# A change to a kernel

A Trainium2 kernel in Tile for eight cores. Each change is traced through the code before it is run; then its result is given, and at the end why.

## The reference

~~~python
import math, functools
import jax, jax.numpy as jnp
from jax import lax
import numpy as np
D_MODEL = 2048
BATCH = 1
SEQ = 256
DEPTH = 2
N_META = 16
N_MIXERS = 2
N_SC_LAYERS = (DEPTH + 1) // 2
N_GDN_LAYERS = DEPTH // 2
SC_WIDTH = 3
GDN_NK = 16
GDN_NV = 32
GDN_DK = 128
GDN_DV = 128
GDN_QK_DIM = GDN_NK * GDN_DK
GDN_V_DIM = GDN_NV * GDN_DV
GDN_CONV_DIM = 2 * GDN_QK_DIM + GDN_V_DIM
GDN_PROJ_DIM = GDN_CONV_DIM + GDN_V_DIM + 2 * GDN_NV
GDN_CONV_WIDTH = 4
CHUNK = 64
D_FF = ((math.ceil(8 * D_MODEL / 3) + 255) // 256) * 256
NORM_EPS = 1e-6
L2_EPS = 1e-6
kernel_name = "hybrid_shortconv_gdn_meta"
def rmsnorm(x, w):
    xf = x.astype(jnp.float32)
    y = xf * lax.rsqrt(jnp.mean(xf * xf, axis=-1, keepdims=True) + NORM_EPS)
    return (y * w.astype(jnp.float32)).astype(x.dtype)
def l2norm(x):
    return x * lax.rsqrt(jnp.sum(x * x, axis=-1, keepdims=True) + L2_EPS)
def causal_depthwise_conv(u, w):
    width = w.shape[0]
    length = u.shape[1]
    up = jnp.pad(u, ((0, 0), (width - 1, 0), (0, 0)))
    return sum(w[j] * up[:, j:j + length] for j in range(width))
def short_conv_mixer(h, w_in, conv_w, w_out):
    b_gate, c_gate, u = jnp.split(h @ w_in, 3, axis=-1)
    y = b_gate * causal_depthwise_conv(c_gate * u, conv_w)
    return y @ w_out
def chunked_gated_delta_rule(q, k, v, g, beta):
    bsz, length, nh, dk = q.shape
    dv = v.shape[-1]
    pad_front = (-N_META) % CHUNK
    pad_back = (-(length + pad_front)) % CHUNK
    n = (length + pad_front + pad_back) // CHUNK
    def prep(t):
        t = jnp.pad(t, [(0, 0), (pad_front, pad_back)] + [(0, 0)] * (t.ndim - 2))
        t = t.reshape((bsz, n, CHUNK) + t.shape[2:])
        return jnp.moveaxis(t, 3, 1)
    q, k, v, g, beta = map(prep, (q, k, v, g, beta))
    q = q * (dk ** -0.5)
    g = jnp.cumsum(g, axis=-1)
    causal = jnp.tril(jnp.ones((CHUNK, CHUNK), dtype=bool))
    strict = jnp.tril(jnp.ones((CHUNK, CHUNK), dtype=bool), k=-1)
    decay = jnp.exp(jnp.where(causal, g[..., :, None] - g[..., None, :], -jnp.inf))
    k_beta = k * beta[..., None]
    v_beta = v * beta[..., None]
    a_mat = jnp.where(strict, jnp.einsum('bhncd,bhnsd->bhncs', k_beta, k) * decay, 0.0)
    eye = jnp.eye(CHUNK, dtype=a_mat.dtype)
    t_mat = lax.linalg.triangular_solve(eye + a_mat, jnp.broadcast_to(eye, a_mat.shape),
                                        left_side=True, lower=True)
    u_c = jnp.einsum('bhncs,bhnsv->bhncv', t_mat, v_beta)
    w_c = jnp.einsum('bhncs,bhnsd->bhncd', t_mat, k_beta * jnp.exp(g)[..., None])
    qk = jnp.einsum('bhncd,bhnsd->bhncs', q, k) * decay
    q_g = q * jnp.exp(g)[..., None]
    k_tail = k * jnp.exp(g[..., -1:] - g)[..., None]
    g_last = jnp.exp(g[..., -1])
    def step(state, inp):
        w_i, u_i, qg_i, qk_i, kt_i, gl_i = inp
        v_new = u_i - jnp.einsum('bhcd,bhdv->bhcv', w_i, state)
        o_i = jnp.einsum('bhcd,bhdv->bhcv', qg_i, state) + jnp.einsum('bhcs,bhsv->bhcv', qk_i, v_new)
        state = state * gl_i[..., None, None] + jnp.einsum('bhcd,bhcv->bhdv', kt_i, v_new)
        return state, o_i
    xs = tuple(jnp.moveaxis(t, 2, 0) for t in (w_c, u_c, q_g, qk, k_tail, g_last))
    s0 = jnp.zeros((bsz, nh, dk, dv), jnp.float32)
    _, o = lax.scan(step, s0, xs)
    o = jnp.transpose(o, (1, 0, 3, 2, 4)).reshape(bsz, n * CHUNK, nh, dv)
    return o[:, pad_front:pad_front + length]
def gated_deltanet_mixer(h, w_in, conv_w, a_log, dt_bias, norm_w, w_out):
    bsz, length, _ = h.shape
    proj = h @ w_in
    qkv, z, b, a = jnp.split(proj, [GDN_CONV_DIM, GDN_CONV_DIM + GDN_V_DIM,
                                    GDN_CONV_DIM + GDN_V_DIM + GDN_NV], axis=-1)
    qkv = jax.nn.silu(causal_depthwise_conv(qkv, conv_w))
    q, k, v = jnp.split(qkv.astype(jnp.float32), [GDN_QK_DIM, 2 * GDN_QK_DIM], axis=-1)
    rep = GDN_NV // GDN_NK
    q = jnp.repeat(l2norm(q.reshape(bsz, length, GDN_NK, GDN_DK)), rep, axis=2)
    k = jnp.repeat(l2norm(k.reshape(bsz, length, GDN_NK, GDN_DK)), rep, axis=2)
    v = v.reshape(bsz, length, GDN_NV, GDN_DV)
    beta = jax.nn.sigmoid(b.astype(jnp.float32))
    g = -jnp.exp(a_log.astype(jnp.float32)) * jax.nn.softplus(
        a.astype(jnp.float32) + dt_bias.astype(jnp.float32))
    o = chunked_gated_delta_rule(q, k, v, g, beta)
    zf = z.astype(jnp.float32).reshape(bsz, length, GDN_NV, GDN_DV)
    o = rmsnorm(o, norm_w) * jax.nn.silu(zf)
    return o.reshape(bsz, length, GDN_V_DIM).astype(h.dtype) @ w_out
def swiglu_ffn(h, w_gate, w_up, w_down):
    return (jax.nn.silu(h @ w_gate) * (h @ w_up)) @ w_down
def setup_float32(seed: int = 0) -> dict:
    key = jax.random.key(0)
    ks = jax.random.split(key, 20)
    f32 = jnp.float32
    def nrm(k, shape, fan_in):
        return jax.random.normal(k, shape, f32) * (fan_in ** -0.5)
    def gain(k, shape):
        return 1.0 + 0.02 * jax.random.normal(k, shape, f32)
    return {
        "x": jax.random.normal(ks[0], (BATCH, SEQ, D_MODEL), f32),
        "meta_tokens": jax.random.normal(ks[1], (N_META, D_MODEL), f32),
        "mixer_norm": gain(ks[2], (DEPTH, D_MODEL)),
        "ffn_norm": gain(ks[3], (DEPTH, D_MODEL)),
        "sc_w_in": nrm(ks[4], (N_SC_LAYERS, D_MODEL, 3 * D_MODEL), D_MODEL),
        "sc_conv_w": nrm(ks[5], (N_SC_LAYERS, SC_WIDTH, D_MODEL), SC_WIDTH),
        "sc_w_out": nrm(ks[6], (N_SC_LAYERS, D_MODEL, D_MODEL), D_MODEL),
        "gdn_w_in": nrm(ks[7], (N_GDN_LAYERS, D_MODEL, GDN_PROJ_DIM), D_MODEL),
        "gdn_conv_w": nrm(ks[8], (N_GDN_LAYERS, GDN_CONV_WIDTH, GDN_CONV_DIM), GDN_CONV_WIDTH),
        "gdn_a_log": jnp.log(jax.random.uniform(ks[9], (N_GDN_LAYERS, GDN_NV), f32, 1.0, 16.0)),
        "gdn_dt_bias": 1.0 + 0.1 * jax.random.normal(ks[10], (N_GDN_LAYERS, GDN_NV), f32),
        "gdn_norm_w": gain(ks[11], (N_GDN_LAYERS, GDN_DV)),
        "gdn_w_out": nrm(ks[12], (N_GDN_LAYERS, GDN_V_DIM, D_MODEL), GDN_V_DIM),
        "ffn_w_gate": nrm(ks[13], (DEPTH, D_MODEL, D_FF), D_MODEL),
        "ffn_w_up": nrm(ks[14], (DEPTH, D_MODEL, D_FF), D_MODEL),
        "ffn_w_down": nrm(ks[15], (DEPTH, D_FF, D_MODEL), D_FF),
        "final_norm": gain(ks[16], (D_MODEL,)),
    }
def reference_float32(x, meta_tokens, mixer_norm, ffn_norm, sc_w_in, sc_conv_w, sc_w_out,
              gdn_w_in, gdn_conv_w, gdn_a_log, gdn_dt_bias, gdn_norm_w, gdn_w_out,
              ffn_w_gate, ffn_w_up, ffn_w_down, final_norm):
    bsz = x.shape[0]
    meta = jnp.broadcast_to(meta_tokens.astype(x.dtype)[None], (bsz, N_META, D_MODEL))
    h = jnp.concatenate([meta, x], axis=1)
    for i in range(DEPTH):
        j = i // N_MIXERS
        hn = rmsnorm(h, mixer_norm[i])
        if i % N_MIXERS == 0:
            h = h + short_conv_mixer(hn, sc_w_in[j], sc_conv_w[j], sc_w_out[j])
        else:
            h = h + gated_deltanet_mixer(hn, gdn_w_in[j], gdn_conv_w[j], gdn_a_log[j],
                                         gdn_dt_bias[j], gdn_norm_w[j], gdn_w_out[j])
        h = h + swiglu_ffn(rmsnorm(h, ffn_norm[i]), ffn_w_gate[i], ffn_w_up[i], ffn_w_down[i])
    return rmsnorm(h, final_norm)[:, N_META:]
_drawn_inputs = setup_float32
def setup_float32(seed=0):
    import zlib
    import numpy as np
    out = dict(_drawn_inputs(seed))
    spreads = {}
    factors = {'ffn_norm': 3.412,
     'gdn_dt_bias': 64.0,
     'gdn_norm_w': 40.046,
     'final_norm': 8.417,
     'gdn_a_log': 8.0}
    for name, (base, spread) in spreads.items():
        noise = np.random.default_rng([zlib.crc32(name.encode()), seed]).standard_normal(out[name].shape)
        drawn = base * np.exp(spread * noise) if base else spread * noise
        out[name] = __import__('jax').numpy.asarray(drawn.astype(out[name].dtype))
    for name, factor in factors.items():
        out[name] = (out[name] * factor).astype(out[name].dtype)
    return out
def setup_inputs():
    return {k: jnp.asarray(v).astype(jnp.bfloat16) for k, v in setup_float32(0).items()}
def reference(**inputs):
    out = reference_float32(**{k: v.astype(jnp.float32) for k, v in inputs.items()})
    return jax.tree.map(lambda v: v.astype(jnp.bfloat16), out)
~~~

## The kernel

This version passes the check below. Parts that the changes do not touch are left out, as marked.

~~~python
import numpy as np
import concourse.bass as bass
from concourse import mybir
BF = mybir.dt.bfloat16
F32 = mybir.dt.float32
AF = mybir.ActivationFunctionType
ALU = mybir.AluOpType
ET = mybir.EngineType
G8 = [list(range(8))]
ALL = ("core_a", "core_b", "hbm")
NT = 272
EPS = 1e-6
RING = 9
JS = {0: (0, 1, 5, 2, 3, 4), 1: (5, 2, 3, 0, 1, 4)}
JD = {0: (0, 1, 2, 3, 5, 4), 1: (2, 3, 0, 1, 5, 4)}
CH = [(0, 16), (16, 128), (144, 128)]
def input_shard_spec():
    return {
        "x": (None, None, ALL),
        "meta_tokens": (None, ALL),
        "mixer_norm": (None, ALL),
        "ffn_norm": (None, ALL),
# ... lines 23 to 32 left out
def _consts():
    import ml_dtypes
    s = np.arange(128)[:, None]
    c = np.arange(128)[None, :]
    blocks = [-1.0 * (s == c), (s <= c), (s > c)]
    for l in range(7):
        b = 1 << l
        blocks.append((s // (2 * b) == c // (2 * b)) & (s // b % 2 == 0) & (c // b % 2 == 1))
    cb = np.concatenate([np.asarray(m, np.float32) for m in blocks], axis=1)
    return cb.astype(ml_dtypes.bfloat16)
def kernel(tc, ins, outs):
    nc = tc.nc
    from contextlib import ExitStack
    es = ExitStack()
    with es:
        _body(tc, nc, ins, outs, es)
def _body(tc, nc, ins, outs, es):
# ... lines 50 to 52 left out
    lp = es.enter_context(tc.sbuf_pool(name="lp", bufs=1))
    pp = es.enter_context(tc.psum_pool(name="pp", bufs=1))
    def acc(name):
        return pp.tile([128, 512], F32, name=name, tag="acc", bufs=4)
    def msc(name, dt=F32):
        return pp.tile([128, 512 if dt == F32 else 1024], dt, name=name, tag="ms", bufs=4)
    mm = nc.tensor.matmul
    seq = {"prev": [], "cur": [], "cls": None}
    def nosync(d, p):
        tc.add_manual_dep(d.ins, p.ins.name, mybir.DependencyInfo(mybir.DependencyClass.NoSync, mybir.DependencyReason.DATA), reason="order")
    def act(cls, out, in_, fn, **kw):
        if cls != seq["cls"]:
            seq["prev"], seq["cur"], seq["cls"] = seq["cur"] or seq["prev"], [], cls
        d = nc.scalar.activation(out, in_, fn, **kw)
        for p in seq["prev"]:
            nosync(d, p)
        seq["cur"].append(d)
        return d
    def slab(tag, name):
        return xp.tile([128, 2176], BF, name=name, tag=tag)
    x, meta = ins["x"], ins["meta_tokens"]
    hraw12 = cp.tile([128, 2, 256], BF, name="hraw12")
    hraw0 = cp.tile([16, 256], BF, name="hraw0")
# ... lines 76 to 81 left out
    idb_t = cp.tile([128, 128], BF, name="idb_t")
    nc.gpsimd.memset(idb_t[:], 1.0)
    nc.gpsimd.affine_select(out=idb_t[:], in_=idb_t[:], pattern=[[-1, 128]], compare_op=ALU.is_equal, fill=0.0, base=0, channel_multiplier=1)
    rows = [lp.tile([4, 128], BF, name="rows_m"), lp.tile([16, 128], BF, name="rows_a"), lp.tile([48, 128], BF, name="rows_b")]
    for t in rows:
        nc.vector.memset(t[:], 0.0)
    R_MN, R_FN, R_SCC, R_GC, R_GN = 0, 4, 8, 14, 46
# ... lines 89 to 93 left out
    cb = cp.tile([128, 10, 128], BF, name="cb")
    ident, nident, tle, mgt = idb_t[:], cb[:, 0], cb[:, 1], cb[:, 2]
    alog = cp.tile([128, 4], BF, name="alog")
    dtb = cp.tile([128, 4], BF, name="dtb")
    fnb = cp.tile([128, 256], BF, name="fnb")
    def row_loads():
        gcw = ins["gdn_conv_w"]
        dl = nc.sync.dma_start
        for r0, k, o in ((0, 2, pid_s * 256), (8, 2, pid_s * 256 + 2048), (16, 4, pid_s * 512 + 4096)):
            dl(out=rows[2][r0:r0 + 4 * k, :], in_=gcw[0, :, bass.ds(o, 128 * k)].rearrange("t (j p) -> t j p", p=128))
        dl(out=rows[2][32:33, :], in_=ins["gdn_norm_w"][:, :])
    def late_loads(after):
        def dl(out, in_):
            d = nc.sync.dma_start(out=out, in_=in_)
            tc.add_manual_dep(d.ins, after.ins.name, mybir.DependencyInfo(mybir.DependencyClass.Sync, mybir.DependencyReason.DATA), reason="throttle")
        dl(out=cb[:], in_=cbt[:, :].rearrange("p (m c) -> p m c", m=10))
        dl(out=alog[:], in_=ins["gdn_a_log"][:, :].broadcast_to([128, 4]))
        dl(out=dtb[:], in_=ins["gdn_dt_bias"][:, :].broadcast_to([128, 4]))
        dl(out=fnb[:], in_=ins["final_norm"][:].rearrange("(o f) -> o f", o=1).broadcast_to([128, 256]))
    eps_t = cp.tile([128, 1], F32, name="eps_t")
    nc.vector.memset(eps_t[:], EPS)
    qeps_t = cp.tile([128, 1], F32, name="qeps_t")
    nc.vector.memset(qeps_t[:], 128.0 * EPS * EPS)
    ones_b = cp.tile([128, 128], BF, name="ones_b")
    nc.vector.memset(ones_b[:], 1.0)
    ones_f = cp.tile([8, 128], F32, name="ones_f")
    nc.vector.memset(ones_f[:], 1.0)
    wrm = cp.tile([128, 1], F32, name="wrm")
    nc.vector.memset(wrm[:], 1.0)
    wrm2 = cp.tile([128, 1], F32, name="wrm2")
    ea = cp.tile([128, 4], F32, name="ea")
    def preload(cls, fn):
        act(cls, wrm2[:], wrm[:], fn)
    preload("rs", AF.Abs_reciprocal_sqrt)
    specs = []
    def add(cols, fn, tag="w4", k=8):
        specs.append((cols, fn, tag, k))
        return len(specs) - 1
    def half(w, col, n, i):
        return lambda t: nc.sync.dma_start(out=t, in_=w[:, bass.ds(col, n)].rearrange("(r i p) c -> p i r c", i=2, p=128)[:, i])
    def half_s(w, c0, n, i):
        return lambda t: nc.sync.dma_start(out=t, in_=w[:, c0:c0 + n].rearrange("(r i p) c -> p i r c", i=2, p=128)[:, i])
    w_in = ins["sc_w_in"][0]
    S_IN = {}
# ... lines 138 to 140 left out
    S_OUT = [add(256, half_s(ins["sc_w_out"][0], 0, 256, i)) for i in range(2)]
    def add_w7(l):
        wg, wu = ins["ffn_w_gate"][l], ins["ffn_w_up"][l]
        def w7(i, q):
            def f(t):
                def src(w, a, b):
                    return w[:, a:b].rearrange("(r i p) c -> p i r c", i=2, p=128)[:, i, 4 * q:4 * q + 4]
                return [nc.sync.dma_start(out=t[:, :, 0:448], in_=src(wg, 256, 704)),
                        nc.sync.dma_start(out=t[:, :, 448:512], in_=src(wu, 640, 704)),
                        nc.sync.dma_start(out=t[:, :, 512:896], in_=src(wu, 256, 640))]
            return f
        gu7 = {}
# ... lines 153 to 156 left out
    def add_ffn(l, gu7=None):
        wg, wu, wd = ins["ffn_w_gate"][l], ins["ffn_w_up"][l], ins["ffn_w_down"][l]
        gu4 = {}
        for i in range(2):
            gu4["g", i] = add(256, half_s(wg, 0, 256, i))
            gu4["u", i] = add(256, half_s(wu, 0, 256, i))
        if gu7 is None:
            gu7 = add_w7(l)
        def dn(j):
            w = wd.rearrange("(r q) c -> q r c", q=704)
            if j < 5:
                return lambda t: nc.sync.dma_start(out=t, in_=w[128 * j:128 * j + 128])
            return lambda t: [nc.sync.dma_start(out=t[64 * q:64 * q + 64, 0:4], in_=w[640:704, 4 * q:4 * q + 4]) for q in range(2)]
# ... lines 170 to 173 left out
    S_BA = add(64, lambda t: nc.sync.dma_start(out=t, in_=w_g[:, 12288:12352].rearrange("(t p) c -> p t c", p=128)), "wba", 16)
    S_K = [add(256, half(w_g, pid_s * 256 + 2048, 256, i)) for i in range(2)]
    S_Z, S_V = [], []
# ... lines 177 to 180 left out
    S_Q = [add(256, half(w_g, pid_s * 256, 256, i)) for i in range(2)]
    w_go = ins["gdn_w_out"][0]
    def gout(c):
        return lambda t: nc.sync.dma_start(out=t, in_=w_go[1024 * c:1024 * (c + 1), :].rearrange("(k p) c -> p k c", p=128))
    S_GO = [add(256, gout(c)) for c in range(4)]
    F1 = add_ffn(1, W7)
    bufs = {"w4": RING, "w7": 4, "wba": 1}
    live = {"w4": 0, "w7": 0, "wba": 0}
# ... lines 189 to 191 left out
    def release(limit, after=None):
        state["limit"], state["after"] = limit, after
        pump()
    def pump(upto=None):
        while state["next"] < min(state["limit"], len(specs)):
            j = state["next"]
            cols, fn, tag, k = specs[j]
            if live[tag] >= bufs[tag]:
                assert upto is None or j > upto, (j, upto, tag)
                break
            t = wp.tile([128, k, cols], BF, name=f"w{j}", tag=tag, bufs=bufs[tag])
            ds = fn(t[:])
            ds = ds if isinstance(ds, list) else [ds]
            assert live[tag] < bufs[tag]
            if state["after"] is not None:
                for d in ds:
                    tc.add_manual_dep(d.ins, state["after"].ins.name, mybir.DependencyInfo(mybir.DependencyClass.Sync, mybir.DependencyReason.DATA), reason="throttle")
                state["after"] = None
            for d, kb in zip(ds, {1: [k * cols // 4], 2: [128, 128], 3: [448, 64, 384]}[len(ds)]):
                lag, tot = 1, kb
                while lag <= len(hist) and tot < (1400 if 3 <= j < 9 else 900):
                    tot += hist[-lag][1]
                    lag += 1
                if len(hist) >= lag:
                    tc.add_manual_dep(d.ins, hist[-lag][0].ins.name, mybir.DependencyInfo(mybir.DependencyClass.Sync, mybir.DependencyReason.DATA), reason="throttle")
# ... lines 217 to 220 left out
    def W(j):
        if j not in wt:
            pump(j)
        return wt[j]
    def free(*js):
        for j in js:
            live[specs[j][2]] -= 1
        pump()
# ... lines 229 to 231 left out
    hres = cp.tile([128, 2, NT], F32, name="hres")
    vec = cp.tile([128, 64], F32, name="vec")
    cdg = cp.tile([128, 38, 128], BF, name="cdg")
    def vectors(t, a, n, k, after=None):
        pv = msc("pv", BF)
        d = nc.tensor.transpose(pv[:, 0:n], t[:], ident[0:n, 0:n])
        if after is not None:
            nosync(d, after)
        nc.vector.tensor_copy(vec[:, a:a + k], pv[:, 0:k])
        if after is not None and n == 48:
            nc.vector.tensor_scalar(vec[:, a:a + 32], vec[:, a:a + 32], 0.5, None, op0=ALU.mult)
    def diags(a, b, after=None):
        d = nc.gpsimd.tensor_tensor(cdg[:, a:b], ident.unsqueeze(1).broadcast_to([128, b - a, 128]),
                                vec[:, R_SCC + a:R_SCC + b].unsqueeze(2).broadcast_to([128, b - a, 128]), ALU.mult)
        if after is not None:
            nosync(d, after)
    vectors(rows[0], 0, 4, 4)
    def rstd_of(ps_ap, n, scale, name):
        r = lp.tile([128, n], F32, name=name, tag="rstd", bufs=2)
        act("rs", r[:], ps_ap, AF.Abs_reciprocal_sqrt, bias=eps_t[:, 0:1], scale=scale)
        return r
    def xg(name, shape, dt=BF):
        return xp.tile(shape, dt, name=name)
    cc1_out = {"x0": slab("e0", "g_x0")[:].rearrange("p (r c) -> p r c", r=8), "x1": slab("e1", "g_x1")[:].rearrange("p (r c) -> p r c", r=8)}
    for nm in ["y0", "y1", "h10", "h11", "a0", "a1", "a2", "a3", "a4", "a5"]:
        cc1_out[nm] = slab("g_" + nm, "g_" + nm)[:].rearrange("p (r c) -> p r c", r=8)
    for nm in ["s0", "s1", "s2"]:
        cc1_out[nm] = xp.tile([8, NT], F32, name="g_" + nm, tag="g_" + nm)[:]
    cc1_names = list(cc1_out) + ["h20", "h21"]
    cc1_shared = list(cc1_out.values())
    cc1_out["h20"], cc1_out["h21"] = cc1_out["y0"], cc1_out["y1"]
    def send(cc, d, nm, src, m=128):
        dst = d[nm]
        k = list(d).index(nm)
        if len(dst.shape) == 2:
            inc = cc.remote_dma_broadcast_einops(dst[:], src, remote_sem=cc.sems[k], repeat="R p f -> S (R p) f")
        elif len(dst.shape) == 4:
            inc = cc.remote_dma_broadcast_einops(dst[:], src, remote_sem=cc.sems[k], repeat="R p a f -> S p R a f")
        else:
            inc = cc.remote_dma_broadcast_einops(dst[0:m], src, remote_sem=cc.sems[k], repeat="R p f -> S p R f")
        cc.wait_inc(cc.sems[k], inc, acquire=[dst[:] if len(dst.shape) == 2 else dst[0:m]])
    sqd = []
    def warm(k, after):
        wps = acc("warm")
        for q in range(k):
            d = mm(wps[:], lhsT=ones_b[:], rhs=cdg[:, 0:4], start=True, stop=True)
            if q == 0:
                nosync(d, after)
    def h_out(cc, d, ps, i, n, wcol, names, stat_ps, o=0, first=False, defer=None):
        hs = hres[:, i, o:o + n]
        if first:
            nc.vector.tensor_copy(hs, ps)
        else:
            nc.vector.tensor_tensor(hs, ps, hs, ALU.add)
        src = ps if first else hs
        hw = lp.tile([128, n], BF, name="hw", tag="hw", bufs=4)
        last_hw[0] = nc.scalar.activation(hw[:], src, AF.Copy, scale=vec[:, wcol + i:wcol + i + 1])
        if names[i] is not None:
            send(cc, d, names[i], hw[:])
        sq = lp.tile([128, n], BF, name="sq", tag="sq", bufs=2)
        sqd.append(nc.scalar.activation(sq[:], src, AF.Square))
        def stat():
            return mm(stat_ps[0:1, 0:n], lhsT=ones_b[:, 0:1], rhs=sq[:], start=(i == 0), stop=(i == 1))
        if defer is None:
            stat()
        else:
            defer.append(stat)
        return hw
    def stat_out(cc, d, nm, stat_ps, n):
        st = lp.tile([1, n], F32, name="st", tag="st", bufs=2)
        c = nc.vector.tensor_copy(st[:], stat_ps[0:1, 0:n])
        send(cc, d, nm, st[:])
        return c
    last_stat = [None]
    last_ac = [None]
    last_hw = [None]
    def stat_in(d, nm, n, name):
        ps = msc("pstat")
        d = mm(ps[:, 0:n], lhsT=ones_f[:], rhs=d[nm][:], start=True, stop=True)
        last_stat[0] = d
        return rstd_of(ps[:, 0:n], n, 1.0 / 2048, name)
    def glu(g_ps, u_ps, rs, n, pa, shift=0):
        m = pa
        gs = lp.tile([128, n], BF, name="gs", tag="gs", bufs=2)
        d = nc.vector.tensor_tensor(gs[0:m], g_ps, rs[0:m], ALU.mult)
        if last_ac[0] is not None:
            nosync(d, last_ac[0])
        us = lp.tile([128, n], BF, name="us", tag="us", bufs=2)
        nosync(nc.vector.tensor_tensor(us[0:m], u_ps, rs[0:m], ALU.mult), d)
        sl = lp.tile([128, n], BF, name="sl", tag="sl", bufs=2)
        act("silu", sl[0:m], gs[0:m], AF.Silu)
        ac = lp.tile([128, n], BF, name="ac", tag="ac", bufs=3)
        last_ac[0] = nc.vector.tensor_tensor(ac[0:m], sl[0:m], us[0:m], ALU.mult)
        return ac
    def gu_w(F, j):
        gu4, gu7, _ = F
        if j < 2:
            return (lambda i, r: W(gu4["g", i])[:, r, 128 * j:128 * j + 128],
                    lambda i, r: W(gu4["u", i])[:, r, 128 * j:128 * j + 128])
        if j < 5:
            a = 128 * (j - 2)
            return (lambda i, r: W(gu7[i, r // 4])[:, r % 4, a:a + 128],
                    lambda i, r: W(gu7[i, r // 4])[:, r % 4, 512 + a:512 + a + 128])
        return (lambda i, r: W(gu7[i, r // 4])[:, r % 4, 384:512],)
    last_gu = [None]
    def ffn_gu(F, cc, d, hn, rs, n, names, last=True, hook=None):
        gu4, gu7, _ = F
        for j in JS[F is F1]:
            ws = gu_w(F, j)
            pss = [acc("gu") for _ in ws]
            for w, ps in zip(ws, pss):
                for i in range(2):
                    for r in range(8):
                        last_gu[0] = mm(ps[:, 0:n], lhsT=w(i, r), rhs=hn[i][:, r, 0:n], start=(i == 0 and r == 0), stop=(i == 1 and r == 7))
            if hook is not None and j == JS[F is F1][0]:
                hook(last_gu[0])
            if j < 5:
                ac = glu(pss[0][:, 0:n], pss[1][:, 0:n], rs, n, 128)
                send(cc, d, names[j], ac[:])
            else:
                ac = glu(pss[0][0:64, 0:n], pss[0][64:128, 0:n], rs, n, 64)
                send(cc, d, names[j], ac[0:64], 64)
                nc.scalar.dma_start(out=d[names[j]][64:128, 0:4], in_=d[names[j]][0:64, 4:8])
            if last and j == 1:
                free(*gu4.values())
            if last and j == 4:
                free(*gu7.values())
    with tc.collective(replica_groups=G8, shared_outs=cc1_shared, sems=len(cc1_out)) as cc:
        stp = msc("stp")
        for i in range(2):
            pt = pp.tile([128, 1024], BF, name="pt", tag="acc", bufs=4)
            for n in range(3):
                o, m = CH[n]
                nc.tensor.transpose(pt[:, o:o + m], hraw[n][0:m, i * 128:(i + 1) * 128], ident[0:m, 0:m])
            h_out(cc, cc1_out, pt[:, 0:NT], i, NT, R_MN, ["x0", "x1"], stp, first=True)
        stat_out(cc, cc1_out, "s0", stp, NT)
        vectors(rows[1], 4, 16, 10)
        diags(0, 6)
        rs0 = stat_in(cc1_out, "s0", NT, "rs0")
        rsq = lp.tile([128, NT], F32, name="rsq", tag="cv", bufs=2)
# ... lines 372 to 374 left out
        for wi in (1, 2, 0):
            for i in range(2):
                ps = acc(f"sc{wi}") if wi else msc("sc0")
                for ii in range(2):
                    for r in range(8):
                        lastmm = mm(ps[:, 0:NT], lhsT=W(S_IN[wi, ii])[:, r, 128 * i:128 * i + 128], rhs=xT[ii][:, r, :],
                                    start=(ii == 0 and r == 0), stop=(ii == 1 and r == 7))
                        if wi == 2 and i == 0 and ii == 0 and r == 0:
                            nosync(lastmm, last_stat[0])
                pss[wi, i] = ps
                if i == 1:
                    free(S_IN[wi, 0], S_IN[wi, 1])
                if wi == 1:
                    cs = lp.tile([128, NT], BF, name="cs", tag="gs", bufs=2)
                    nc.vector.tensor_tensor(cs[:], ps[:, 0:NT], rsq[:], ALU.mult)
                    cus[i] = cs
                elif wi == 2:
                    cu = lp.tile([128, NT + 2], BF, name="cu", tag="cu", bufs=2)
# ... lines 393 to 397 left out
                    ts[i] = lp.tile([128, NT], BF, name="tcv", tag="bs", bufs=2)
                    nc.vector.tensor_tensor(ts[i][:], cv[:, 0:NT], rs0[:], ALU.mult)
                else:
                    y = lp.tile([128, NT], BF, name="y", tag="ac", bufs=3)
                    yop = nc.vector.tensor_tensor(y[:], ps[:, 0:NT], ts[i][:], ALU.mult)
                    send(cc, cc1_out, f"y{i}", y[:])
        release(F0[1][0, 1], yop)
        yg = [cc1_out["y0"], cc1_out["y1"]]
        pm = [acc("so0"), acc("so1")]
        for ii in range(2):
            for m in range(2):
                for r in range(8):
                    d = mm(pm[m][:, 0:NT], lhsT=W(S_OUT[ii])[:, r, 128 * m:128 * m + 128], rhs=yg[ii][:, r, :],
                           start=(ii == 0 and r == 0), stop=(ii == 1 and r == 7))
                    if ii == 0 and r == 0:
                        nosync(d, lastmm)
                    if ii == 0 and m == 0 and r == 7:
                        vectors(rows[2], 14, 48, 48, after=d)
# ... lines 416 to 420 left out
        for m in range(2):
            h_out(cc, cc1_out, pm[m][:, 0:NT], m, NT, R_FN, ["h10", "h11"], stp)
        st1 = stat_out(cc, cc1_out, "s1", stp, NT)
        release(S_K[0], st1)
        late_loads(st1)
# ... lines 426 to 428 left out
        rs1 = stat_in(cc1_out, "s1", NT, "rs1")
        ffn_gu(F0, cc, cc1_out, hn, rs1, NT, [f"a{j}" for j in range(6)])
        release(S_V[0][0], last_ac[0])
        preload("rs", AF.Abs_reciprocal_sqrt)
        pm = [acc("dn0"), acc("dn1")]
# ... lines 434 to 450 left out
    def four(tag, name):
        return slab(tag, name)[:, 0:2048].rearrange("p (l h c) -> p l h c", l=4, h=4)
# ... lines 453 to 455 left out
    x0t = lp.tile([16, 4, 4, 16], BF, name="x0t")
    uv0 = lp.tile([16, 2, 4, 16], BF, name="uv0")
    XM = {0: [x0t[:, l] for l in range(4)], 1: [xmt[l // 4][:, l % 4] for l in range(7)], 2: [xmt[2 + l // 4][:, l % 4] for l in range(7)]}
    U = {0: uv0[:, 0]}
    V = {0: uv0[:, 1], 1: nvt[:, 0], 2: nvt[:, 1]}
    NB = {0: None, 1: nvt[:, 2], 2: nvt[:, 3]}
    nb0 = lp.tile([16, 4, 16], BF, name="nb0")
# ... lines 463 to 474 left out
    rtok = lp.tile([128, 3], F32, name="rtok")
# ... lines 476 to 478 left out
    def proj(sts, col, name, o=0):
        ps = acc(name)
        for ii in range(2):
            for r in range(8):
                mm(ps[:, 0:NT - o], lhsT=W(sts[ii])[:, r, col:col + 128], rhs=hn[ii][:, r, o:NT], start=(ii == 0 and r == 0), stop=(ii == 1 and r == 7))
        return ps
    pdt = [lp.tile([128, NT + 3], BF, name=f"pd{q}") for q in range(3)]
# ... lines 486 to 488 left out
    def silu_half(out, u, n, cls="exp"):
        th = lp.tile([128, NT], F32, name="th", tag="cv", bufs=2)[:, 0:n]
        act(cls, th, u, AF.Tanh)
        nc.vector.scalar_tensor_tensor(out, th, 1.0, u, ALU.add, ALU.mult)
    def conv_silu(ps, r0, st, out, gate=None):
        pd = pdt[pdc[0] % 3]
        pdc[0] += 1
        d = nc.vector.tensor_tensor(pd[:, 3:], ps[:, 0:NT], rs2[:], ALU.mult)
        if gate is not None:
            nosync(d, gate)
        cv = acc("cvp")
        for t in range(4):
            mm(cv[:, 0:NT], lhsT=cdg[:, r0 - R_SCC + st * t], rhs=pd[:, t:NT + t], start=(t == 0), stop=(t == 3))
        silu_half(out, cv[:, 0:NT], NT)
    kT = lp.tile([128, 2, NT], BF, name="kT")
    qT = lp.tile([128, 2, NT], BF, name="qT")
    vT = lp.tile([128, 4, NT], BF, name="vT")
    zT = lp.tile([128, 4, 256], BF, name="zT")
    bat = lp.tile([128, 3, 2, 4], F32, name="bat")
# ... lines 508 to 517 left out
    ut = wp.tile([128, 16, 64], BF, name="ut", tag="wba", bufs=1)
# ... lines 519 to 523 left out
    sa = lp.tile([128, 3, 4], F32, name="sa")
    nc.vector.tensor_tensor(sa[:], ba_, dtb[:].unsqueeze(1).broadcast_to([128, 3, 4]), ALU.add)
    sn = lp.tile([128, 3, 4], F32, name="sn")
# ... lines 527 to 532 left out
    beta = lp.tile([128, 3, 4], F32, name="beta")
    act("exp", beta[:], bb, AF.Tanh, scale=0.5)
    nc.vector.tensor_scalar(beta[:], beta[:], 1.0, 0.5, op0=ALU.add, op1=ALU.mult)
    nbeta = lp.tile([128, 3, 4], F32, name="nbeta")
    nc.vector.tensor_scalar(nbeta[:], beta[:], -1.0, None, op0=ALU.mult)
    gt = lp.tile([128, 3, 4], F32, name="gt")
    nc.vector.scalar_tensor_tensor(gt[:], sn[:], -1.0, ea[:].unsqueeze(1).broadcast_to([128, 3, 4]), ALU.mult, ALU.mult)
    ghi = lp.tile([128, 3, 4], BF, name="ghi")
    nc.vector.tensor_copy(ghi[:], gt[:])
    glo = lp.tile([128, 3, 4], BF, name="glo")
    nc.vector.tensor_tensor(glo[:], gt[:], ghi[:], ALU.subtract)
    DT, EGB = {}, {}
    for n, (o, m) in enumerate(CH):
# ... lines 546 to 553 left out
        ps = msc("pd")
# ... lines 555 to 557 left out
        DT[n] = lp.tile([128, 4, 128], BF, name=f"dt{n}")
        act("exp", DT[n][0:m, :, 0:m], pv_[0:m, :, 0:m], AF.Exp)
        if n > 0:
# ... lines 561 to 563 left out
            EGB[n] = lp.tile([128, 4, 128], BF, name=f"egb{n}")
            act("exp", EGB[n][:], ps2[:].rearrange("p (h c) -> p h c", h=4), AF.Exp)
    for h in range(2):
        sq = lp.tile([128, NT], BF, name="sq2", tag="sq", bufs=2)
        nc.vector.tensor_tensor(sq[:], kT[:, h], kT[:, h], ALU.mult)
        ps = msc("pn")
        mm(ps[:, 0:NT], lhsT=ones_b[:], rhs=sq[:], start=True, stop=True)
        r = rstd_of(ps[:, 0:NT], NT, 1.0, "rl2")
        nc.vector.tensor_tensor(kT[:, h], kT[:, h], r[:], ALU.mult)
    preload("exp", AF.Tanh)
    def heads(t):
        return t.rearrange("p (a b) c -> p a b c", a=2)
    def v4(ps):
        return ps[:].rearrange("p (h c) -> p h c", h=4)
# ... lines 578 to 580 left out
    bl0 = lp.tile([16, 4, 4, 16], BF, name="bl0")
    BL = {0: [bl0[:, l] for l in range(4)]}
    for n in (1, 2):
        BL[n] = [bsl[n][l // 4][:, l % 4] for l in range(7)]
    def mask_b(n, l, eng):
        m = CH[n][1]
        return eng.tensor_tensor(BL[n][l], NB[n], cb[0:m, 3 + l, 0:m].unsqueeze(1).broadcast_to([m, 4, m]), ALU.mult)
    ps = msc("pkk0")
    for h in range(2):
        mm(ps[0:16, 16 * h:16 * h + 16], lhsT=kT[:, h, 0:16], rhs=kT[:, h, 0:16], start=True, stop=True)
    nc.vector.tensor_tensor(heads(NB[0]), ps[0:16, 0:32].rearrange("p (a c) -> p a c", a=2).unsqueeze(2).broadcast_to([16, 2, 2, 16]),
                            heads(DT[0][0:16, :, 0:16]), ALU.mult)
# ... lines 593 to 596 left out
    for n in (1, 2):
        o, m = CH[n]
        ps = msc("pkk")
        for h in range(2):
            mm(ps[0:m, 128 * h:128 * h + m], lhsT=kT[:, h, o:o + m], rhs=kT[:, h, o:o + m], start=True, stop=True)
        nc.vector.tensor_tensor(heads(NB[n]), ps[:, 0:256].rearrange("p (a c) -> p a c", a=2).unsqueeze(2).broadcast_to([128, 2, 2, 128]),
                                heads(dtb4[:, n - 1]), ALU.mult)
# ... lines 604 to 607 left out
    for l in range(1, 7):
        for n in (1, 2):
            mbd = mask_b(n, l, nc.vector if l < 2 else nc.gpsimd)
    def cols(t, l, bit):
        return t.rearrange("p h (g two b) -> p h g two b", two=2, b=1 << l)[:, :, :, bit]
    def hcols(t, l, bit):
        return t.rearrange("p (g two b) -> p g two b", two=2, b=1 << l)[:, :, bit]
    def pv3(t, m, l, k):
        return t[0:m, k * 2 * m:(k + 1) * 2 * m].rearrange("p (h g b) -> p h g b", h=4, b=1 << l)
    def level(l, ns, pool):
        lastl = {n: (2 << l) >= CH[n][1] for n in ns}
        pa = {n: pool(n) for n in ns}
        for n in ns:
            m = CH[n][1]
            for h in range(4):
                mm(pv3(pa[n], m, l, 0)[:, h], lhsT=BL[n][l][:, h, :], rhs=hcols(V[n][:, h], l, 0), start=True, stop=True)
        for n in ns:
            nc.scalar.activation(cols(XM[n][l], l, 0), pv3(pa[n], CH[n][1], l, 0), AF.Copy)
        for n in ns:
            m, vc = CH[n][1], cols(V[n], l, 0)
            if l == 0:
                nc.vector.tensor_tensor(vc, vc, cols(XM[n][l], l, 0), ALU.add)
            elif not lastl[n]:
                for h in range(4):
                    mm(pv3(pa[n], m, l, 1)[:, h], lhsT=U[n][:, h], rhs=hcols(XM[n][l][:, h], l, 0), start=True, stop=True)
        for n in ns:
            if l > 0 and not lastl[n]:
                vc = cols(V[n], l, 0)
                nc.vector.tensor_tensor(vc, vc, pv3(pa[n], CH[n][1], l, 1), ALU.add)
        for n in ns:
            m, uc = CH[n][1], cols(U[n], l, 1)
            if n == 0:
                for h in range(4):
                    mm(pv3(pa[n], m, l, 2)[:, h], lhsT=XM[n][l][:, h], rhs=hcols(U[n][:, h], l, 1), start=True, stop=True)
                nc.vector.tensor_tensor(uc, uc, pv3(pa[n], m, l, 2), ALU.add)
                continue
            pu = msc("pu")
            for h in range(4):
                mm(pv3(pu, m, l, 0)[:, h], lhsT=ident[0:m, 0:m], rhs=hcols(U[n][:, h], l, 1), start=True, stop=False)
                mm(pv3(pu, m, l, 0)[:, h], lhsT=XM[n][l][:, h], rhs=hcols(U[n][:, h], l, 1), start=False, stop=True)
            nc.scalar.activation(uc, pv3(pu, m, l, 0), AF.Copy)
    for l in range(7):
# ... lines 650 to 652 left out
    def zproj(h):
        ps = proj(S_Z[h // 2], 128 * (h % 2), "pz", 16)
        zs = zT[:, h]
        nosync(nc.vector.scalar_tensor_tensor(zs, ps[:, 0:256], 0.5, rs2[:, 16:NT], ALU.mult, ALU.mult), gate)
        silu_half(zs, zs, 256)
        if h % 2:
            free(*S_Z[h // 2])
    QKT, KTL, VTOK, QG, KG = {}, {}, {}, {}, {}
# ... lines 661 to 668 left out
    for n, (o, m) in enumerate(CH):
        pt = msc("ptv", BF)
        for h in range(4):
            nc.tensor.transpose(pt[0:m, 128 * h:128 * h + 128], vT[:, h, o:o + m], ident)
        VTOK[n] = lp.tile([128, 4, 128], BF, name=f"vtok{n}")
        nc.scalar.activation(VTOK[n][0:m], pt[0:m, 0:512].rearrange("p (h c) -> p h c", h=4), AF.Copy)
        if n < 2:
            pt = msc("ptk", BF)
            for h in range(2):
                nc.tensor.transpose(pt[0:m, 128 * h:128 * h + 128], kT[:, h, o:o + m], ident)
            wk = lp.tile([128, 4], F32, name=f"wk{n}")
            nc.vector.tensor_tensor(wk[0:m], DT[n][0:m, :, m - 1], (beta if n == 0 else nbeta)[0:m, n], ALU.mult)
            KTL[n] = lp.tile([128, 4, 128], BF, name=f"ktl{n}")
            nc.vector.tensor_tensor(heads(KTL[n][0:m]),
                                    pt[0:m, 0:256].rearrange("p (a c) -> p a c", a=2).unsqueeze(2).broadcast_to([m, 2, 2, 128]),
                                    heads(wk[0:m].unsqueeze(2)).broadcast_to([m, 2, 2, 128]), ALU.mult)
        if n > 0:
            KG[n] = lp.tile([128, 4, 128], BF, name=f"kg{n}")
            nosync(nc.gpsimd.tensor_tensor(heads(KG[n][:]), kT[:, :, o:o + m].unsqueeze(2).broadcast_to([128, 2, 2, 128]), heads(EGB[n][:]), ALU.mult), mbd)
            nc.gpsimd.tensor_tensor(DT[n][:], dtb4[:, n - 1], tle.unsqueeze(1).broadcast_to([128, 4, 128]), ALU.mult)
    cc2_out = {}
    sl2 = {}
    def view(tag, q, r, c):
        if tag not in sl2:
            sl2[tag] = slab(tag, "t_" + tag)
        return sl2[tag][:, q * 1024:q * 1024 + r * c].rearrange("p (r c) -> p r c", r=r)
    for hf in range(2):
        for a in range(2):
            cc2_out[f"o{hf}{a}"] = view([["g_h10", "g_h11"], ["g_a0", "g_a1"]][hf][a], 0, 16, 128).rearrange("p (r a) c -> p r a c", a=2)
        for i in range(2):
            cc2_out[f"h{hf}{i}"] = view(f"e{hf}", i, 8, 128)
        cc2_out[f"s{hf}"] = xp.tile([8, 128], F32, name=f"g_s{hf}", tag=f"g_s3{hf}")[:]
        for j in range(6):
            cc2_out[f"a{hf}{j}"] = view([["g_a2", "g_a3", "e2"], ["g_a4", "g_a5", "e3"]][hf][j // 2], j % 2, 8, 128)
    cc2_shared = [t[:] for t in cc2_out.values()]
    cc2_out["f00"] = view("g_h10", 0, 8, 258)
    cc2_out["f10"] = view("g_h11", 0, 8, 130)
    cc2_out["f11"] = sl2["g_h11"][:, 1040:2080].rearrange("p (r c) -> p r c", r=8)
    def split_copy(dst, src):
        nc.scalar.activation(dst[:, 0:2], src[:, 0:2], AF.Copy)
        nc.vector.tensor_copy(dst[:, 2:4], src[:, 2:4])
    with tc.collective(replica_groups=G8, shared_outs=cc2_shared, sems=len(cc2_out)) as cc:
        st = {"S": None}
        SS, VN = {0: None}, {}
        def scan(n):
            S = st["S"]
            o, m = CH[n]
            if S is None:
                R = VTOK[n]
            else:
                ps = msc("pks")
                for h in range(4):
                    mm(v4(ps)[:, h], lhsT=nident, rhs=VTOK[n][:, h], start=True, stop=False)
                    mm(v4(ps)[:, h], lhsT=KG[n][:, h], rhs=S[:, h], start=False, stop=True)
                R = lp.tile([128, 4, 128], BF, name=f"R{n}", tag="R", bufs=2)
                split_copy(R, v4(ps))
            ps = msc("pvn")
            for h in range(4):
                mm(v4(ps)[0:m, h], lhsT=U[n][0:m, h, 0:m], rhs=R[0:m, h], start=True, stop=True)
            vn = lp.tile([128, 4, 128], BF, name=f"vn{n}", tag="vn", bufs=3)
            split_copy(vn[0:m], v4(ps)[0:m])
            Sn = None
            if n < 2:
                ps = msc("psn")
                if S is not None:
                    Sg = lp.tile([128, 4, 128], BF, name="Sg")
                    nc.gpsimd.tensor_tensor(Sg[:], S[:], EGB[n][:, :, m - 1:m].broadcast_to([128, 4, 128]), ALU.mult)
                for h in range(4):
                    if S is not None:
                        mm(v4(ps)[:, h], lhsT=ident, rhs=Sg[:, h], start=True, stop=False)
                    mm(v4(ps)[:, h], lhsT=KTL[n][0:m, h], rhs=vn[0:m, h], start=(S is None), stop=True)
                Sn = lp.tile([128, 4, 128], BF, name=f"S{n}")
                split_copy(Sn, v4(ps))
            SS[n + 1], VN[n] = Sn, vn
            st["S"] = Sn
        def o_out(n):
            S, vn = SS[n], VN[n]
            for a in range(2):
                c0 = 128 * (n - 1)
                po = msc("po")
                pov = po[:, 0:256].rearrange("p (h c) -> p h c", h=2)
                for hh in range(2):
                    h = 2 * a + hh
                    mm(pov[:, hh], lhsT=S[:, h], rhs=QG[n][:, h], start=True, stop=False)
                    mm(pov[:, hh], lhsT=vn[:, h], rhs=QKT[n][:, h], start=False, stop=True)
                sq = lp.tile([128, 2, 128], BF, name="osq", tag="osq", bufs=2)
                nc.scalar.activation(sq[:], pov, AF.Square)
                zo = lp.tile([128, 2, 128], BF, name="on", tag="on", bufs=2)
                nc.vector.scalar_tensor_tensor(zo[:], zT[:, 2 * a:2 * a + 2, c0:c0 + 128], vec[:, R_GN:R_GN + 1], pov, ALU.mult, ALU.mult)
                pq = msc("pon")
                mm(pq[:, 0:256], lhsT=ones_b[:], rhs=q2[:, a, c0:c0 + 128].unsqueeze(1).broadcast_to([128, 2, 128]), start=True, stop=False)
                d = mm(pq[:, 0:256], lhsT=ones_b[:], rhs=sq[:], start=False, stop=True)
                warm(2, d)
                ro = lp.tile([128, 2, 128], F32, name="oro", tag="oro", bufs=2)
                act("rs1", ro[:], pq[:, 0:256].rearrange("p (h c) -> p h c", h=2), AF.Abs_reciprocal_sqrt, bias=qeps_t[:, 0:1], scale=1.0 / 128)
                of = lp.tile([128, 272], BF, name="of", tag="hw", bufs=4)[:, 0:256].rearrange("p (h c) -> p h c", h=2)
                nc.vector.tensor_tensor(of, zo[:], ro[:], ALU.mult)
                send(cc, cc2_out, f"o{n - 1}{a}", of)
        scan(0)
        scan(1)
        q2 = lp.tile([128, 2, 256], BF, name="q2")
        for n in (1, 2):
            QKT[n] = lp.tile([128, 4, 128], BF, name=f"qkt{n}")
            QG[n] = lp.tile([128, 4, 128], BF, name=f"qg{n}")
        for h in range(2):
            conv_silu(proj(S_Q, 128 * h, "pq"), R_GC + h, 2, qT[:, h])
            for n in (1, 2):
                o, m = CH[n]
                hs = slice(2 * h, 2 * h + 2)
                ps = msc("pqk")
                mm(ps[:, 0:m], lhsT=kT[:, h, o:o + m], rhs=qT[:, h, o:o + m], start=True, stop=True)
                (nc.vector if n == 1 else nc.gpsimd).tensor_tensor(QG[n][:, hs], qT[:, h, o:o + m].unsqueeze(1).broadcast_to([128, 2, 128]), EGB[n][:, hs], ALU.mult)
                nc.vector.tensor_tensor(QKT[n][:, hs], ps[:, 0:m].unsqueeze(1).broadcast_to([m, 2, m]), DT[n][:, hs], ALU.mult)
            nc.scalar.activation(q2[:, h], qT[:, h, 16:NT], AF.Square, scale=0.128)
            if h == 0:
                scan(2)
# ... lines 785 to 789 left out
        def stats(hf, after):
            for f in defer:
                nosync(f(), after)
            del defer[:]
            stat_out(cc, cc2_out, f"s{hf}", stps[hf], 128)
        stps = {}
        for hf in range(2):
            o = CH[hf + 1][0]
            og = [cc2_out[f"o{hf}{a}"] for a in range(2)]
            stps[hf] = msc("stp")
            for m in range(2):
                ps = acc("go")
                for a in range(2):
                    for r in range(8):
                        for j in (2 * a, 2 * a + 1):
                            kt = 4 * r + j
                            d = mm(ps[:, 0:128], lhsT=W(S_GO[kt // 8])[:, kt % 8, 128 * m:128 * m + 128], rhs=og[a][:, r, j % 2, :],
                                   start=(kt == 0), stop=(kt == 31))
                    if hf == 1 and m == 0 and a == 0:
                        stats(0, d)
                h_out(cc, cc2_out, ps[:, 0:128], m, 128, R_FN + 2, [f"h{hf}0", f"h{hf}1"], stps[hf], o=o, defer=defer)
        free(*S_GO)
        rs3 = {}
        for hf in range(2):
            hn1 = [cc2_out[f"h{hf}0"], cc2_out[f"h{hf}1"]]
            if hf == 0:
                rs3[0] = stat_in(cc2_out, "s0", 128, "rs30")
            else:
                rs3[1] = stat_in(cc2_out, "s1", 128, "rs31")
            ffn_gu(F1, cc, cc2_out, hn1, rs3[hf], 128, [f"a{hf}{j}" for j in range(6)], last=(hf == 1),
                   hook=(lambda d: stats(1, d)) if hf == 0 else None)
        preload("rs", AF.Abs_reciprocal_sqrt)
        for hf in range(2):
            o = CH[hf + 1][0]
            hb = lp.tile([128, 2, 128], BF, name=f"hb{hf}", tag="hb", bufs=2)
            nc.vector.tensor_copy(hb[:], hres[:, :, o:o + 128])
            parts = [(0, 256)] if hf == 0 else [(0, 128), (128, 128)]
            for c, (c0, cn) in enumerate(parts):
                ps = acc("fin")
                for i in range(2):
                    if c0 <= 128 * i < c0 + cn:
                        mm(ps[:, 128 * i - c0:128 * i - c0 + 128], lhsT=hb[:, i], rhs=ident, start=(128 * i == c0), stop=False, skip_group_check=True)
                for j in JD[1]:
                    for r in range(8 if j < 5 else 4):
                        mm(ps[:, 0:cn], lhsT=cc2_out[f"a{hf}{j}"][:, r, :], rhs=W(F1[2][j])[:, r, c0:c0 + cn],
                           start=False, stop=(j == JD[1][-1] and r == 7), skip_group_check=True)
                ft = lp.tile([128, cn + 2], BF, name="ft", tag=f"ft{cn}", bufs=len(parts))
                fs = lp.tile([128, 1], F32, name=f"fs{hf}{c}")
                jk = lp.tile([128, 256], BF, name="jk", tag="jk", bufs=1)
                nc.scalar.activation(jk[:, 0:cn], ps[:, 0:cn], AF.Square, accum_out=fs[:])
                nc.vector.tensor_tensor(ft[:, 0:cn], ps[:, 0:cn], fnb[:, c0:c0 + cn], ALU.mult)
                nc.vector.tensor_copy(ft[:, cn:cn + 1], fs[:])
                nc.vector.tensor_tensor(ft[:, cn + 1:cn + 2], fs[:], ft[:, cn:cn + 1], ALU.subtract)
                send(cc, cc2_out, f"f{hf}{c}", ft[:])
            tot = lp.tile([128, 1], F32, name=f"tot{hf}")
            for c, (c0, cn) in enumerate(parts):
                t = tot if c == 0 else lp.tile([128, 1], F32, name="totb")
                nc.vector.reduce_sum(t[:], cc2_out[f"f{hf}{c}"][:, :, cn:cn + 2], axis=mybir.AxisListType.XY)
            if len(parts) > 1:
                nc.vector.tensor_tensor(tot[:], tot[:], t[:], ALU.add)
            rf = lp.tile([128, 1], F32, name=f"rf{hf}")
            act("rs", rf[:], tot[:], AF.Abs_reciprocal_sqrt, bias=eps_t[:, 0:1], scale=1.0 / 2048)
            ot = slab(f"g_y{hf}", f"ot{hf}")[:, 0:2048].rearrange("p (r c) -> p r c", r=8)
            R1 = 6
            for c, (c0, cn) in enumerate(parts):
                fg = cc2_out[f"f{hf}{c}"]
                nc.vector.tensor_scalar(ot[:, 0:R1, c0:c0 + cn], fg[:, 0:R1, 0:cn], rf[:, 0:1], None, op0=ALU.mult)
                nc.scalar.activation(ot[:, R1:8, c0:c0 + cn], fg[:, R1:8, 0:cn], AF.Copy, scale=rf[:, 0:1])
            rows_o = outs[0][0, 128 * hf:128 * hf + 128, :]
            nc.sync.dma_start(out=rows_o[:, 0:256 * R1], in_=ot[:, 0:R1].rearrange("p r c -> p (r c)"))
            nc.scalar.dma_start(out=rows_o[:, 256 * R1:2048], in_=ot[:, R1:8].rearrange("p r c -> p (r c)"))
~~~

## The check

Each version is built for the chip and then run in the instruction-level simulator with its race detector on. The run must end, and the outputs must be finite and agree with the reference within bounds. A version can fail by a data race, a semaphore race, a deadlock, NaN or inf, wrong values, a read of memory that it has not written, or a refusal by the build. The simulator fills memory that was never written with NaN and refuses most reads of bytes that still belong to an earlier tile. Tile gives a tile its slot at its first write; tiles of one tag take their slots in the order in which the code first writes them, while other ready work may be reordered; a deadlock over slots is found when the kernel is built. The race detector takes semaphore waits and drains, with what follows from them, as order. Queue order serves between TensorE's matmuls and transposes, except in the row-tile case below; on another engine it does not order a compute instruction's write after an earlier compute instruction's read, whatever the distance. It also counts as data races, when nothing orders them, two engines on one PSUM bank and 32-partition quadrant, reads included; two matmuls from different row tiles of one tiling mode into one bank and quadrant; and two Pool instructions in which different Q7 cores both read or both write the same 16 partitions, the cores being counted from each operand's start partition. A wait on an engine's compute instruction covers its earlier compute instructions. Most reads of SBUF or PSUM bytes last written under another tensor's name are refused, padding included.

## Change 1, to the kernel above

~~~diff
--- before.py
+++ after.py
@@ -260,8 +260,8 @@
     cc1_names = list(cc1_out) + ["h20", "h21"]
     cc1_shared = list(cc1_out.values())
     cc1_out["h20"], cc1_out["h21"] = cc1_out["y0"], cc1_out["y1"]
-    def send(cc, d, nm, src, m=128):
-        dst = d[nm]
+    def send(cc, d, nm, src, m=128, f32=False):
+        dst = d[nm].bitcast(F32) if f32 else d[nm]
         k = list(d).index(nm)
         if len(dst.shape) == 2:
             inc = cc.remote_dma_broadcast_einops(dst[:], src, remote_sem=cc.sems[k], repeat="R p f -> S (R p) f")
@@ -702,8 +702,8 @@
             cc2_out[f"a{hf}{j}"] = view([["g_a2", "g_a3", "e2"], ["g_a4", "g_a5", "e3"]][hf][j // 2], j % 2, 8, 128)
     cc2_shared = [t[:] for t in cc2_out.values()]
     cc2_out["f00"] = view("g_h10", 0, 8, 258)
-    cc2_out["f10"] = view("g_h11", 0, 8, 130)
-    cc2_out["f11"] = sl2["g_h11"][:, 1040:2080].rearrange("p (r c) -> p r c", r=8)
+    cc2_out["f10"] = view("g_h11", 0, 8, 194)
+    cc2_out["f11"] = sl2["g_h11"][:, 1552:2080].rearrange("p (r c) -> p r c", r=8)
     def split_copy(dst, src):
         nc.scalar.activation(dst[:, 0:2], src[:, 0:2], AF.Copy)
         nc.vector.tensor_copy(dst[:, 2:4], src[:, 2:4])
@@ -819,32 +819,35 @@
             ffn_gu(F1, cc, cc2_out, hn1, rs3[hf], 128, [f"a{hf}{j}" for j in range(6)], last=(hf == 1),
                    hook=(lambda d: stats(1, d)) if hf == 0 else None)
         preload("rs", AF.Abs_reciprocal_sqrt)
+        lastf = None
         for hf in range(2):
             o = CH[hf + 1][0]
             hb = lp.tile([128, 2, 128], BF, name=f"hb{hf}", tag="hb", bufs=2)
             nc.vector.tensor_copy(hb[:], hres[:, :, o:o + 128])
-            parts = [(0, 256)] if hf == 0 else [(0, 128), (128, 128)]
+            parts = [(0, 256)] if hf == 0 else [(0, 192), (192, 64)]
             for c, (c0, cn) in enumerate(parts):
                 ps = acc("fin")
                 for i in range(2):
-                    if c0 <= 128 * i < c0 + cn:
-                        mm(ps[:, 128 * i - c0:128 * i - c0 + 128], lhsT=hb[:, i], rhs=ident, start=(128 * i == c0), stop=False, skip_group_check=True)
+                    lo, hi = max(c0, 128 * i), min(c0 + cn, 128 * i + 128)
+                    if lo < hi:
+                        d = mm(ps[:, lo - c0:hi - c0], lhsT=hb[:, i], rhs=ident[:, lo - 128 * i:hi - 128 * i], start=(lo == c0), stop=False, skip_group_check=True)
+                        if lastf is not None:
+                            nosync(d, lastf)
                 for j in JD[1]:
                     for r in range(8 if j < 5 else 4):
-                        mm(ps[:, 0:cn], lhsT=cc2_out[f"a{hf}{j}"][:, r, :], rhs=W(F1[2][j])[:, r, c0:c0 + cn],
+                        d = mm(ps[:, 0:cn], lhsT=cc2_out[f"a{hf}{j}"][:, r, :], rhs=W(F1[2][j])[:, r, c0:c0 + cn],
                            start=False, stop=(j == JD[1][-1] and r == 7), skip_group_check=True)
-                ft = lp.tile([128, cn + 2], BF, name="ft", tag=f"ft{cn}", bufs=len(parts))
-                fs = lp.tile([128, 1], F32, name=f"fs{hf}{c}")
+                ft = lp.tile([128, cn // 2 + 1], F32, name="ft", tag=f"ft{cn}", bufs=1)
+                ftb = ft[:].bitcast(BF)
+                lastf = d
                 jk = lp.tile([128, 256], BF, name="jk", tag="jk", bufs=1)
-                nc.scalar.activation(jk[:, 0:cn], ps[:, 0:cn], AF.Square, accum_out=fs[:])
-                nc.vector.tensor_tensor(ft[:, 0:cn], ps[:, 0:cn], fnb[:, c0:c0 + cn], ALU.mult)
-                nc.vector.tensor_copy(ft[:, cn:cn + 1], fs[:])
-                nc.vector.tensor_tensor(ft[:, cn + 1:cn + 2], fs[:], ft[:, cn:cn + 1], ALU.subtract)
-                send(cc, cc2_out, f"f{hf}{c}", ft[:])
+                nc.scalar.activation(jk[:, 0:cn], ps[:, 0:cn], AF.Square, accum_out=ft[:, cn // 2:cn // 2 + 1])
+                nosync(nc.vector.tensor_tensor(ftb[:, 0:cn], ps[:, 0:cn], fnb[:, c0:c0 + cn], ALU.mult), last_ac[0])
+                send(cc, cc2_out, f"f{hf}{c}", ft[:], f32=True)
             tot = lp.tile([128, 1], F32, name=f"tot{hf}")
             for c, (c0, cn) in enumerate(parts):
                 t = tot if c == 0 else lp.tile([128, 1], F32, name="totb")
-                nc.vector.reduce_sum(t[:], cc2_out[f"f{hf}{c}"][:, :, cn:cn + 2], axis=mybir.AxisListType.XY)
+                nc.vector.reduce_sum(t[:], cc2_out[f"f{hf}{c}"][:, :, cn:cn + 2].bitcast(F32), axis=mybir.AxisListType.XY)
             if len(parts) > 1:
                 nc.vector.tensor_tensor(tot[:], tot[:], t[:], ALU.add)
             rf = lp.tile([128, 1], F32, name=f"rf{hf}")
~~~

### Trace

1. Hunks, in order.
 - `send` gains `f32=False` and may take `dst` as `d[nm].bitcast(F32)`. It feeds the remote write and the `acquire` list. The semaphore index `k` is still computed from the name.
 - `f10` becomes 8 x 194 bf16 on slab `g_h11`. `f11` becomes columns 1552 to 2080 of that slab.
 - The last loop gains `lastf`, and `parts` for `hf == 1` become (0,192) and (192,64). The identity matmuls slice by `lo`/`hi`, and a NoSync edge is added on TensorE.
 - `ft` becomes F32 `[128, cn // 2 + 1]` with bufs 1 and a bf16 view `ftb`. `fs`, the copy and the subtract go. `accum_out` lands in `ft`. The product gains a NoSync edge to `last_ac[0]`, and `send` uses `f32=True`.
 - `reduce_sum` reads a two-element bf16 slice bitcast to F32.

2. Does the new split of `g_h11` overlap or overrun? `view("g_h11", 0, 8, 194)` takes columns 0 to 1552, since 8*194 = 1552. `f11` takes 1552:2080, which is 528 = 8*66 columns. The slab has 2176 columns. The two views are adjacent and disjoint, and together end at 2080, the same end as before. The rearrange `p (r c) -> p r c` with r=8 gives c=66, which is cn+2 for cn=64, and 194 is cn+2 for cn=192.

3. Is each bitcast legal? The row of `f00` is 258 bf16, giving 129 fp32. `f10` has 194, giving 97, and `f11` has 66, giving 33. Row steps are 516, 388 and 132 bytes, all multiples of 4. The view of `f11` starts at 3104 bytes into the slab, also a multiple of 4. The innermost run is contiguous in each. The Trainium skill asks on its SBUF page that an operand start at a multiple of its element size; slabs are padded to 32 bytes, so these starts meet it.

4. Do source and destination shapes agree in `send`? `ft` has cn//2+1 columns: 129, 97 and 33. `dst[0:m]` is [128, 8, 129], [128, 8, 97] and [128, 8, 33]. With `R p f -> S p R f` each core fills its own r slot. Source and destination are both F32, so no cast is asked of the DMA. `k` comes from `list(d).index(nm)`, and the names and their number are unchanged, so `sems=len(cc2_out)` still covers f00, f10 and f11, each with its own semaphore and one send. No wait can be met by another part's increment.

5. Could a peer still be reading the old contents when an f block arrives? `g_h10` and `g_h11` held `o00` and `o01`. Their readers are the `go` matmuls of half 0. A core sends f only after its `fin` matmuls have read `a{hf}{j}` from all cores, and each core produces those after its gathered `h` data, which depend on every core's `go` sums. The chain closes the overwrite for `f00`. For `f10` and `f11` the same chain through `a1j` holds. Columns 2048 to 2080 lie past `o01` and belonged to `h11` in the first collective, whose readers come much earlier still.

6. Accumulation of `fin`. For hf=0 the part is (0,256): i=0 gives lo,hi = 0,128 with start true; i=1 gives 128,256 with start false, as before. For hf=1, c=0: i=0 gives ps 0:128, `ident[:, 0:128]`, start true. Then i=1 gives lo=128, hi=192, ps 128:192, `ident[:, 0:64]`, start false. The PSUM page of the Trainium skill says that a first-flag matmul clears bits over the whole 2 KiB bank, and a later matmul without it overwrites where the bit is clear. So columns 128:192 are overwritten by the residual, then every `a` product adds. For c=1: i=0 gives lo=192, hi=128 and is skipped; i=1 gives ps 0:64, `ident[:, 64:128]`, start true because lo == c0. The residual channels 192 to 255 match `W(...)[:, r, 192:256]`.

7. Is the last flag and the loop right? `JD[1]` ends in 4, so the stop falls at j=4, r=7. For j=5, r runs 0 to 3. Middle trip, j=1, r=3: ps[:, 0:192] against weight columns 0:192, well inside one bank. `d` after the loop is the last matmul, a TensorE instruction, and becomes `lastf`.

8. Can the new edges form a cycle? On TensorE, the identity matmul of hf=1 c=0 follows the last matmul of hf=0, and c=1 follows c=0. Both targets are earlier in the code and wait on nothing later. The acc tag has four slots and `fin` takes three in sequence. On VectorE the product follows `last_ac[0]`, set by the last `glu` of half 1. That `glu` needs gathered `h1` data and weights, neither of which waits on any f block. Every core sends its half-1 activations without waiting for f. No cycle.

9. Do the two writers of `ft` collide? `accum_out=ft[:, cn//2:cn//2+1]` writes bytes 2cn to 2cn+4. `ftb[:, 0:cn]` writes bytes 0 to 2cn. For cn=192 these are 384:388 and 0:384. They are disjoint, and the whole of `ft` is written before the send. Could the send miss one writer because one was written through a bf16 view? The view is of the same tile `ft[:]`, so its accesses belong to that tile and the send of `ft[:]` depends on both. Both engines read the `fin` bank; these are accesses to one tile in one bank, which are serialized between engines.

10. Were waits removed with `fs` and its copies? Those only carried the sum to `ft`; now the activation itself is the producer and the send waits on it. Tags `ft256`, `ft192`, `ft64` have bufs 1 but each is written exactly once, so no slot is reused. Space shrinks: three tiles of 516, 388 and 132 bytes against 516 and two of 260, with `fs` gone.

11. Does the sum keep its value? Before, high and low bf16 pieces were added; now one fp32 word per r is read. The slice `[:, :, cn:cn + 2].bitcast(F32)` is [128, 8, 1] with a start of 2cn bytes, a multiple of 4, and it reads exactly the word of `accum_out`. For hf=1, `tot` holds c=0, `totb` c=1, then they add: 192+64 channels on each of 8 cores is 2048, matching the scale 1/2048.

12. Output coverage: `ot[:, 0:6, c0:c0+cn]` and `ot[:, 6:8, ...]` fill 0:192 and 192:256 for all eight r. `fg` columns 0:cn are the bf16 products. Every output byte is written before the stores.

13. Weighing: shapes, byte ranges, accumulation flags and order edges all close. The riskiest new access is the fp32 remote write into a bf16 slab that is then read as bf16; even row widths and the disjoint views at 1552 close it, with the `acquire` on the same `dst` guarding the reads. The forecast is a pass, with small doubt over how the bitcast views are tracked.

Verdict before the run: it passes the check (chance of passing: 87 in 100).

### Result

The version passed the check.

## Why change 1 passed

A near version produced NaN or inf:

~~~text
concourse.bass_interp.WorkerFailure: Worker process crashed during simulation: 2 (exit code 1), 7 (exit code 1)
Worker 2 raised bass_rust.NonfiniteError: ft_2701 has 1 nan elements, 0.0030281007751937986%
(The other workers' errors are in this exception's `raised`, and on stderr.)
~~~

From that version to this one:

~~~diff
--- before.py
+++ after.py
@@ -261,6 +261,6 @@
     cc1_shared = list(cc1_out.values())
     cc1_out["h20"], cc1_out["h21"] = cc1_out["y0"], cc1_out["y1"]
-    def send(cc, d, nm, src, m=128):
-        dst = d[nm]
+    def send(cc, d, nm, src, m=128, f32=False):
+        dst = d[nm].bitcast(F32) if f32 else d[nm]
         k = list(d).index(nm)
         if len(dst.shape) == 2:
@@ -838,10 +838,11 @@
                         d = mm(ps[:, 0:cn], lhsT=cc2_out[f"a{hf}{j}"][:, r, :], rhs=W(F1[2][j])[:, r, c0:c0 + cn],
                            start=False, stop=(j == JD[1][-1] and r == 7), skip_group_check=True)
-                ft = lp.tile([128, cn + 2], BF, name="ft", tag=f"ft{cn}", bufs=len(parts))
+                ft = lp.tile([128, cn // 2 + 1], F32, name="ft", tag=f"ft{cn}", bufs=1)
+                ftb = ft[:].bitcast(BF)
                 lastf = d
                 jk = lp.tile([128, 256], BF, name="jk", tag="jk", bufs=1)
-                nc.scalar.activation(jk[:, 0:cn], ps[:, 0:cn], AF.Square, accum_out=ft[:, cn:cn + 2].bitcast(F32))
-                nosync(nc.vector.tensor_tensor(ft[:, 0:cn], ps[:, 0:cn], fnb[:, c0:c0 + cn], ALU.mult), last_ac[0])
-                send(cc, cc2_out, f"f{hf}{c}", ft[:])
+                nc.scalar.activation(jk[:, 0:cn], ps[:, 0:cn], AF.Square, accum_out=ft[:, cn // 2:cn // 2 + 1])
+                nosync(nc.vector.tensor_tensor(ftb[:, 0:cn], ps[:, 0:cn], fnb[:, c0:c0 + cn], ALU.mult), last_ac[0])
+                send(cc, cc2_out, f"f{hf}{c}", ft[:], f32=True)
             tot = lp.tile([128, 1], F32, name=f"tot{hf}")
             for c, (c0, cn) in enumerate(parts):
~~~

The easiest place to break was the fp32 sum that now travels in the same buffer as bf16 products. In this version `ft` is an F32 tile, `accum_out=ft[:, cn // 2:cn // 2 + 1]` writes a true fp32 word, only the products go through the bf16 view `ftb`, and `send(..., f32=True)` moves F32 to F32.

The near version kept `ft` as BF, wrote the sum through `ft[:, cn:cn + 2].bitcast(F32)` and sent `ft[:]` as bf16. Its run stopped with "ft_2701 has 1 nan elements, 0.0030281007751937986%". One element in 128*258 = 33024 is that percentage, so the tile is the part of 256 columns. The low half of an fp32 word holds arbitrary mantissa bits; read as bf16, a half whose exponent bits are all ones with a nonzero fraction is a NaN. The sum itself was likely finite. The rule, from the message, is that the simulator checks a tile's values for NaN; that it checks them in the dtype in which they are accessed is inferred from the two versions.

The bytes sent have the same layout in both. Here the send and `reduce_sum` access the sum as F32, and the later bf16 reads `fg[:, 0:R1, 0:cn]` and `fg[:, R1:8, 0:cn]` stop before the sum's word.

On a chip. No chip run of this version is shown, and a pass in the simulator leaves that open.

The trace in hindsight. The forecast was right. Steps 9 and 11 carry it: the sum occupies bytes 2cn to 2cn+4 and is read as one aligned fp32 word. Step 4 checked F32 against F32 in `send`, but only for casts; no step asked what the sum's halves would be when read as bf16, the risk that the near version met.

Step 10 is right that space shrinks, but its list of tile sizes can mislead: the `ft` tiles total 1036 bytes before and after the change, and the saving is only the three `fs` tiles.

The result settles the doubt in step 13 over "how the bitcast views are tracked". Step 5's overwrite chain rests on cross-core data flow that the pass also bears out.

To carry over. When an fp32 value is packed into a bf16 buffer, check for the tile and for each send and read of its bytes in which dtype they are accessed, since an arbitrary half-word read as bf16 can be a NaN to the simulator.
